# A change to a kernel

A Trainium2 kernel in Tile. Each change is traced through the code before it is run; then its result is given, and at the end why.

## The inputs

From the reference program:

~~~python
D_MODEL = 1024
BATCH = 1
SEQ = 512
DEPTH = 1
CTX_LEN = 256
GRID_W = 64
CHUNK = 128
ROWS_PER_CHUNK = CHUNK // GRID_W
EPS = 1e-6
SSD_HEAD_DIM = 64
SSD_HEADS = D_MODEL // SSD_HEAD_DIM
SSD_WIDTH = SSD_HEADS * SSD_HEAD_DIM
SSD_GROUPS = 4
SSD_STATE = 128
SSD_CONV = 3
DT_MIN = 0.001
DT_MAX = 0.1
GN = SSD_GROUPS * SSD_STATE
N_XBC = SSD_WIDTH + 2 * GN
N_SCAN = N_XBC + 2 * SSD_HEADS
MLP_WIDTH = D_MODEL
MLP_GROUP_DIM = 128
MLP_GROUPS = MLP_WIDTH // MLP_GROUP_DIM
N_IN = N_SCAN + SSD_WIDTH + 2 * MLP_WIDTH + 2 * D_MODEL
N_EXPERTS = 16
EXPERT_FF = D_MODEL
CAPACITY_FACTOR = 2
kernel_name = 'hybrid_ssd_gmlp_ecmoe_dit_prefix'
_first_inputs = setup_inputs
_narrow_inputs = setup_inputs
~~~

The reference program's inputs, by name, type and shape:

~~~text
x: float32 [1, 512, 1024]
c: float32 [1, 1024]
ctx: float32 [1, 256, 1024]
c_ctx: float32 [1024]
ada_w: float32 [1, 1024, 6144]
ada_b: float32 [1, 6144]
norm1_w: float32 [1, 1024]
norm2_w: float32 [1, 1024]
w_in: float32 [1, 1024, 7200]
conv_w: float32 [1, 3, 2048]
conv_b: float32 [1, 2048]
dt_bias: float32 [1, 2, 16]
a_log: float32 [1, 2, 16]
d_skip: float32 [1, 16]
ssd_norm_w: float32 [1, 1024]
sgu_ln_w: float32 [1, 1024]
sgu_ln_b: float32 [1, 1024]
w_s: float32 [1, 8, 128, 128]
b_s: float32 [1, 8, 128]
w_pa: float32 [1, 1024, 1024]
w_pb: float32 [1, 1024, 1024]
w_o: float32 [1, 1024, 1024]
router_w: float32 [1, 1024, 16]
w_gate: float32 [1, 16, 1024, 1024]
w_up: float32 [1, 16, 1024, 1024]
w_down: float32 [1, 16, 1024, 1024]
final_norm_w: float32 [1024]
~~~

## The kernel

This version passes the check below. Parts that the changes do not touch are left out, as marked.

~~~python
from contextlib import ExitStack
import concourse.bass as bass
import concourse.tile as tile
from concourse import mybir
from concourse._compat import with_exitstack
F32 = mybir.dt.float32
F32R = mybir.dt.float32r
BF = mybir.dt.bfloat16
I32 = mybir.dt.int32
I16 = mybir.dt.int16
AF = mybir.ActivationFunctionType
OP = mybir.AluOpType
PSUM = bass.MemoryType.PSUM
DRAM = bass.MemoryType.DRAM
EPS = 1e-6
GELU_C = 0.7978845608028654
GELU_K = 0.044715
NT = 4
NK = 8
NG = 4
NE = 16
NF = 7
NW = 6
AHEAD = 3
SEGB, RBB, EB, GQB = 2, 2, 2, 1
LAST = ((0, 512, 4), (512, 896, 4), (896, 1024, 4))
ONACT = (1, 3)
# ... lines 28 to 34 left out
):
    nc = tc.nc
    V, S, G, T = nc.vector, nc.scalar, nc.gpsimd, nc.tensor
    load = nc.sync.dma_start
    def dram(t, off, ap):
        return bass.AP(tensor=t.tensor, offset=t.offset + off, ap=ap)
    def row_bc(t, off=0, n=1024):
        return dram(t, off, [[0, 128], [1, n]])
    xr, outr = x.rearrange("b s d -> (b s) d"), out.rearrange("b s d -> (b s) d")
    cr = ctx_tok.rearrange("b s d -> (b s) d")
    W = w_in.rearrange("l k n -> (l k) n")
    ADA = ada_w.rearrange("l k n -> (l k) n")
    con = ctx.enter_context(tc.tile_pool(name="con", bufs=1))
    wp = ctx.enter_context(tc.tile_pool(name="wp", bufs=2))
    big = ctx.enter_context(tc.tile_pool(name="big", bufs=2))
    es_s = ExitStack()
    sp = es_s.enter_context(tc.tile_pool(name="sp", bufs=2))
    drp = ctx.enter_context(tc.tile_pool(name="drp", bufs=1, space=DRAM))
    es_mid, es_hl, es_xm, es_xmc = ExitStack(), ExitStack(), ExitStack(), ExitStack()
    mid = es_mid.enter_context(tc.tile_pool(name="mid", bufs=1, side="right"))
    hl = es_hl.enter_context(tc.tile_pool(name="hl", bufs=2, side="right"))
    xmp = es_xm.enter_context(tc.tile_pool(name="xmp", bufs=1, side="right"))
    xcp = es_xmc.enter_context(tc.tile_pool(name="xcp", bufs=1, side="right"))
    def wtile():
        return wp.tile([128, 2048], F32, name="w")
    def split(hi, lo, src, lo_eng=None):
        S.copy(hi, src)
        (lo_eng or V).tensor_sub(lo, src, hi.bitcast(F32))
    def wsplit(hi, lo, src, lo_eng=None):
        with tc.high_priority():
            split(hi, lo, src, lo_eng)
    jp = sp.tile([128, 128], I32, bufs=1)
    G.iota(jp, pattern=[[1, 128]], base=0, channel_multiplier=-1)
    ident = con.tile([128, 128], F32)
    V.tensor_scalar(ident, jp, 0.0, None, op0=OP.is_equal)
    vr = sp.tile([128, 128], F32, bufs=1)
    def rows(r0, t, off, n, way=nc.gpsimd):
        way.dma_start(vr[r0:r0 + n, :], dram(t, off, [[128, n], [1, 128]]))
# ... lines 73 to 76 left out
    xt = big.tile([128, NT, 1024], F32, name="F")
# ... lines 78 to 84 left out
    CW, CB, SNW, LNW, LNB = 40, 88, 104, 112, 120
    le = sp.tile([128, 128], F32, bufs=1)
    ge = sp.tile([128, 128], F32, bufs=1)
    lt = sp.tile([128, 128], F32, bufs=1)
    gt = sp.tile([128, 128], F32, bufs=1)
    ones = mid.tile([128, 128], F32)
    identr = mid.tile([128, 128], F32R)
    V.tensor_scalar(le, jp, 0.0, None, op0=OP.is_ge)
    V.tensor_scalar(ge, jp, 0.0, None, op0=OP.is_le)
    V.tensor_scalar(gt, jp, 0.0, None, op0=OP.is_lt)
    V.tensor_scalar(lt, jp, 0.0, None, op0=OP.is_gt)
    V.tensor_scalar(identr, jp, 0.0, None, op0=OP.is_equal)
    G.memset(ones, 1.0)
    jm = sp.tile([128, 32], I32, bufs=1)
    G.iota(jm, pattern=[[1, 32]], base=128, channel_multiplier=-1)
    V.tensor_scalar(jm, jm, 31, None, op0=OP.bitwise_and)
    sel32 = con.tile([128, 32], F32)
    V.tensor_scalar(sel32, jm, 0.0, None, op0=OP.is_equal)
    i16 = con.tile([16, 16], BF)
    V.tensor_scalar(i16, jm[:16, :16], 0.0, None, op0=OP.is_equal)
    alog = sp.tile([128, 32], F32, bufs=1)
    nc.gpsimd.dma_start(alog, row_bc(a_log, 0, 32))
    dtb = sp.tile([128, 1], F32, bufs=1)
    G.memset(dtb, 0.0)
    nc.gpsimd.dma_start(dtb[0:32, :], dram(dt_bias, 0, [[1, 32], [1, 1]]))
    dsk = sp.tile([128, NK], F32, bufs=1)
    for s in range(2):
        nc.gpsimd.dma_start(dsk[64 * s:64 * s + 64, :], dram(d_skip, s, [[0, 64], [2, NK]]))
    def rsqrt(o, v, scr, n):
        a, y = scr
        V.tensor_scalar(a.bitcast(I32), v.bitcast(I32), 1, None, op0=OP.logical_shift_right)
        V.tensor_scalar(y.bitcast(I32), a.bitcast(I32), -1.0, float(0x5F3759DF), op0=OP.mult, op1=OP.add)
        V.tensor_mul(a, y, y)
        V.tensor_mul(a, a, v)
        V.scalar_tensor_tensor(a, a, -10.0 / 3, a, op0=OP.add, op1=OP.mult)
        V.scalar_tensor_tensor(y, a, 5.0, y, op0=OP.add, op1=OP.mult)
        V.tensor_mul(a, y, y)
        V.scalar_tensor_tensor(a, a, -0.5 * 0.375 ** 3, v, op0=OP.mult, op1=OP.mult)
        V.scalar_tensor_tensor(o, a, 1.5 * 0.375, y, op0=OP.add, op1=OP.mult)
    def conv(pl, pc, m, dl, dc):
        w0, w1, w2 = (hv[:, CW + 16 * k + m:CW + 16 * k + m + 1] for k in range(3))
        b = hv[:, CB + m:CB + m + 1]
        for p, k, d in ((pl, 512, dl), (pc, 256, dc)):
            if p is None:
                continue
            tm = sp.tile([128, 512], F32, name="tm")[:, :k]
            S.activation(tm, p, AF.Identity, bias=b, scale=w1)
            V.scalar_tensor_tensor(tm[:, 1:k], p[:, 0:k - 1], w0, tm[:, 1:k], op0=OP.mult, op1=OP.add)
            V.scalar_tensor_tensor(tm[:, 0:k - 1], p[:, 1:k], w2, tm[:, 0:k - 1], op0=OP.mult, op1=OP.add)
            S.activation(d, tm, AF.Tanh)
            V.scalar_tensor_tensor(d, d, 1.0, tm, op0=OP.add, op1=OP.mult)
    es_p = ExitStack()
    ps = es_p.enter_context(tc.tile_pool(name="ps", bufs=4, space=PSUM))
    def acc():
        return ps.tile([128, 512], F32, name="acc")
    def aux():
        return ps.tile([128, 512], F32, name="aux")
    with tc.tile_pool(name="st", bufs=2) as st:
        vc = mid.tile([128, 128], F32)
        hv = sp.tile([128, 128], F32, bufs=1)
# ... lines 145 to 148 left out
        adc = sp.tile([128, NK], F32, bufs=1)
        V.tensor_scalar(adc, vc[:, 32:40], 1.0, None, op0=OP.add)
        scp = mid.tile([128, NK, 32], F32)
        V.memset(scp, 0.0)
        th = st.tile([128, 16], F32)
# ... lines 154 to 158 left out
        def load_ada(kt):
            aw[kt] = wtile() if kt % 2 else st.tile([128, 2048], F32, name="aw", bufs=1)
            a4 = aw[kt].rearrange("p (k s j) -> p k s j", k=NK, s=2)
            for s in range(2):
                load(a4[:, :, s, :], dram(ADA, s * 1024 + kt * 128, [[6144, 128], [6144 * 128, NK], [1, 128]]))
        def load_g0(kt):
            wr[kt] = st.tile([128, 512], F32, name="w0", bufs=AHEAD)
            r = slice(kt * 128, kt * 128 + 128)
            load(wr[kt][:, 0:256], W[r, 0:256])
            load(wr[kt][:, 256:384], W[r, 1024:1152])
            load(wr[kt][:, 384:512], W[r, 1536:1664])
        ct = st.tile([128, 4096], F32, bufs=1)
# ... lines 171 to 177 left out
        ss = st.tile([128, 6], F32)
        rr = st.tile([128, 6], F32)
        sc1 = st.tile([128, 6], F32)
        sc2 = st.tile([128, 6], F32)
        toks = [xt[:, t, :] for t in range(NT)] + [ct[:, t * 1024:(t + 1) * 1024] for t in range(2)]
        junk = st.tile([128, 1024], BF, bufs=1)
# ... lines 184 to 194 left out
        mod = sp.tile([128, NK, 4], F32, bufs=1)
        def gemv(kt):
# ... lines 197 to 201 left out
            ar = st.tile([128, 256], F32, name="ar")
# ... lines 203 to 212 left out
        xT = big.tile([128, NK, 512], F32, name="F")
# ... lines 214 to 226 left out
        xmh = xmp.tile([128, NK, 512], F32R, name="xmh")
        xml = xmp.tile([128, NK, 512], F32R, name="xml")
        xch = xcp.tile([128, NK, 256], F32R)
        xcl = xcp.tile([128, NK, 256], F32R)
# ... lines 231 to 233 left out
        def modulate(kt):
            if kt + AHEAD < NK:
                load_g0(kt + AHEAD)
            wh = hl.tile([128, 1024], F32R, name="wh")[:, :512]
            wl = hl.tile([128, 1024], F32R, name="wl")[:, :512]
            split(wh, wl, wr[kt])
            V.tensor_scalar(xT[:, kt, :], xT[:, kt, :], mod[:, kt, 2:3], mod[:, kt, 0:1], op0=OP.mult, op1=OP.add)
            split(xmh[:, kt, :], xml[:, kt, :], xT[:, kt, :])
            V.tensor_scalar(cT[:, kt, :], cT[:, kt, :], mod[:, kt, 3:4], mod[:, kt, 1:2], op0=OP.mult, op1=OP.add)
            split(xch[:, kt, :], xcl[:, kt, :], cT[:, kt, :])
            return wh, wl
        def project0(kt, wh, wl):
# ... lines 246 to 251 left out
            for b in range(3):
                bs = slice(b * 128, (b + 1) * 128)
                first = st_ and b < 2
                T.matmul(cslot[b], wh[:, bs], xch[:, kt, :], start=first, stop=False, skip_group_check=True)
                T.matmul(cslot[b], wh[:, bs], xcl[:, kt, :], start=False, stop=False, skip_group_check=True)
                T.matmul(cslot[b], wl[:, bs], xch[:, kt, :], start=False, stop=sp_, skip_group_check=True)
        pv = aux()
        T.transpose(pv[:, :128], vr, ident)
        V.tensor_copy(vc[:, 40:], pv[:, 40:128])
        V.tensor_scalar(hv[:, 40:], vc[:, 40:], 0.5, None, op0=OP.mult)
# ... lines 262 to 270 left out
        y = big.tile([128, NK, 512], F32, name="F")
        grp = {}
        def new_group(g):
            grp[g] = dict(
                BT=sp.tile([128, 512], F32, name="BT"), CT=sp.tile([128, 512], F32, name="CT"),
                xk=sp.tile([128, NT, 256], F32, name="xk"), bk=sp.tile([128, NT, 128], F32, name="bk"),
                xck=sp.tile([128, 2, 256], F32, name="xck"), bck=sp.tile([128, 2, 128], F32, name="bck"))
            return grp[g]
        def to_tokens(src, csrc, dst, cdst):
            p = aux()
            for t in range(NT):
                T.transpose(p[:, t * 128:(t + 1) * 128], src[:, t * 128:(t + 1) * 128], ident)
            S.copy(dst, p.rearrange("p (t n) -> p t n", t=NT))
            p = aux()
            for t in range(2):
                T.transpose(p[:, t * 128:(t + 1) * 128], csrc[:, t * 128:(t + 1) * 128], ident)
            V.tensor_copy(cdst, p[:, :256].rearrange("p (t n) -> p t n", t=2))
        def finish(g, kind, pl, pc):
            d = grp[g]
            m = (2 * g, 2 * g + 1, 8 + g, 12 + g)[kind]
            dl = (y[:, 2 * g, :], y[:, 2 * g + 1, :], d["BT"], d["CT"])[kind]
            cx = sp.tile([128, 256], F32, name="cx") if kind < 3 else None
            conv(pl, pc, m, dl, cx)
            if kind < 2:
                cs = slice(kind * 128, kind * 128 + 128)
                to_tokens(dl, cx, d["xk"][:, :, cs], d["xck"][:, :, cs])
            elif kind == 2:
                to_tokens(dl, cx, d["bk"], d["bck"])
        new_group(0)
        for b in range(4):
            finish(0, b, acc0[b], cslot[b] if b < 3 else None)
    es_d = ExitStack()
    sd = es_d.enter_context(tc.tile_pool(name="sd", bufs=2))
    def hl_tile(a, b):
        return [hl.tile([128, 1024], F32R, name=n)[:, :a * b].rearrange("p (a b) -> p a b", a=a) for n in ("wh", "wl")]
    def block(p, wh, wl, rh, rl):
        for kt in range(NK):
            T.matmul(p, wh[:, kt, :], rh[:, kt, :], start=kt == 0, stop=False)
            T.matmul(p, wh[:, kt, :], rl[:, kt, :], start=False, stop=False)
            T.matmul(p, wl[:, kt, :], rh[:, kt, :], start=False, stop=kt == NK - 1)
    def w_cols(src, c0, n):
        return dram(src, c0, [[src.shape[1], 128], [128 * src.shape[1], NK], [1, n]])
    scr = sd.tile([128, 2, 512], F32, name="seg", bufs=SEGB).rearrange("p a b -> p (a b)")
    dtw = scr[:, :256].rearrange("p (k n) -> p k n", k=NK)
    load(dtw, w_cols(W, 2048, 32))
    scr = sd.tile([128, 2, 512], F32, name="seg", bufs=SEGB).rearrange("p a b -> p (a b)")
    dth = scr[:, :768]
    for o, n, parts in ((0, 512, (xT,)), (512, 256, (xch.bitcast(F32), xcl.bitcast(F32)))):
        p = acc()[:, :n]
        ops = [(k, a) for k in (0, 4) for a in parts]
        for i, (k, a) in enumerate(ops):
            for q in range(4):
                T.matmul(p[32 * q:32 * q + 32, :], dtw[:, k + q, :], a[:, k + q, :],
# ... lines 324 to 326 left out
    for t in range(6):
        T.matmul(p[:, 32 * t:32 * t + 32], dth[:, 128 * t:128 * t + 128], sel32, start=True, stop=True)
    dt = sp.tile([128, 6, 32], F32, bufs=1)
    dA = sp.tile([128, 6, 32], F32, bufs=1)
    w2 = sp.tile([128, 6, 32], F32, bufs=1)
    cd = sp.tile([128, 6, 32], F32, bufs=1)
    cum = sp.tile([128, NT, 32], F32, bufs=1)
    scr = sd.tile([128, 2, 512], F32, name="seg", bufs=SEGB).rearrange("p a b -> p (a b)")
    da, db, dc, de = (scr[:, 192 * k:192 * k + 192] for k in range(4))
    V.tensor_copy(da, p[:, :192])
    V.scalar_tensor_tensor(db, da, -1.0, da, op0=OP.mult, op1=OP.max)
    S.activation(db, db, AF.Exp, scale=-1.0)
    V.tensor_scalar(dc, db, 2.0, None, op0=OP.add)
# ... lines 340 to 345 left out
    V.scalar_tensor_tensor(de, de, 1.0, db, op0=OP.add, op1=OP.mult)
    V.tensor_scalar(da, da, 0.0, None, op0=OP.max)
    V.scalar_tensor_tensor(dt.rearrange("p t h -> p (t h)"), de, 2.0, da, op0=OP.mult, op1=OP.add)
    S.activation(alog, alog, AF.Exp)
# ... lines 350 to 352 left out
    pe3 = p[:, 128:320].rearrange("p (t h) -> p t h", h=32)
    for s, (cu, en) in enumerate(((le, gt), (ge, lt))):
        h = slice(16 * s, 16 * s + 16)
        T.matmul(pc3[:, :, h], cu, dA[:, 0:NT, h], start=True, stop=True)
        T.matmul(pe3[:, :, h], en, dA[:, :, h], start=True, stop=True)
    T.matmul(p[:, 320:512], ones, dA.rearrange("p t h -> p (t h)"), start=True, stop=True)
    V.tensor_copy(cum, pc3)
    S.activation(w2, pe3, AF.Exp)
# ... lines 361 to 363 left out
    for t in range(NT):
        T.transpose(p[:32, 128 * t:128 * t + 128], cum[:, t, :], ident)
    scr = sd.tile([128, 2, 512], F32, name="seg", bufs=SEGB)
    V.tensor_scalar(scr[:32, 0, :], p[:32, :], -1.0, None, op0=OP.mult)
    cumd = drp.tile([32, 512], F32)
    load(cumd, scr[:32, 0, :])
    def cum_rows(m):
        rf = sd.tile([128, 2, 512], F32, name="seg", bufs=SEGB)
        rb = sd.tile([128, 2, 512], F32, name="rb", bufs=RBB)
# ... lines 373 to 375 left out
        E = []
        for s in range(2):
            e = sd.tile([128, 512], F32, name=f"E{s}", bufs=EB)
# ... lines 379 to 384 left out
    def bc4(a, n):
        return a[:, :, :, None].to_broadcast([128, a.shape[1], 4, n])
    def ssd_group(g):
# ... lines 388 to 390 left out
        for t in range(NT):
            ts_ = slice(t * 128, t * 128 + 128)
            T.matmul(cb[:, ts_], d["BT"][:, ts_], d["CT"][:, ts_], start=True, stop=True)
        H = []
        for s in range(2):
            hs = slice(16 * s + 4 * g, 16 * s + 4 * g + 4)
            xw = sd.tile([128, NT, 256], F32, name="xw")
            G.tensor_mul(xw[:, 0:2].rearrange("p t (h q) -> p t h q", h=4),
                         d["xck"].rearrange("p t (h q) -> p t h q", h=4), bc4(w2[:, 4:6, hs], 64))
            p = aux().rearrange("p (t n) -> p t n", t=2)
            for t in range(2):
                T.matmul(p[:, t, :], d["bck"][:, t, :], xw[:, t, :], start=True, stop=True)
            hin = sd.tile([128, NT, 256], F32, name="hin")
            H.append(hin)
            def cdb(t):
                return cd[:, t, hs, None].to_broadcast([128, 4, 64])
            def h4(a):
                return a.rearrange("p (h q) -> p h q", h=4)
            i0, o0 = (0, 1) if s == 0 else (1, 0)
            first = 0 if s == 0 else 3
            V.tensor_mul(h4(hin[:, first, :]), h4(p[:, i0, :]), cdb(4 + o0))
            V.tensor_add(hin[:, first, :], hin[:, first, :], p[:, o0, :])
            xw = sd.tile([128, NT, 256], F32, name="xw")
            t0 = 0 if s == 0 else 1
            G.tensor_mul(xw[:, 0:3].rearrange("p t (h q) -> p t h q", h=4),
                         d["xk"][:, t0:t0 + 3].rearrange("p t (h q) -> p t h q", h=4), bc4(w2[:, t0:t0 + 3, hs], 64))
            order = (0, 1, 2) if s == 0 else (3, 2, 1)
            p = None
            for k, t in enumerate(order):
                if k != 1:
                    p = aux().rearrange("p (t n) -> p t n", t=2)
                j = k % 2 if k < 2 else 0
                T.matmul(p[:, k % 2, :], d["bk"][:, t, :], xw[:, t - t0, :], start=True, stop=True)
                if k == 0:
                    continue
                for kk in ((0, 1) if k == 1 else (2,)):
                    tt = order[kk]
                    nx = tt + 1 if s == 0 else tt - 1
                    V.tensor_mul(h4(hin[:, nx, :]), h4(hin[:, tt, :]), cdb(tt))
                    V.tensor_add(hin[:, nx, :], hin[:, nx, :], p[:, kk % 2, :])
            yield
        cbm = []
        for s, mask in enumerate((le, ge)):
            q = sd.tile([128, 512], F32, name=f"cb{s}", bufs=1)
# ... lines 435 to 437 left out
        for b in range(2):
# ... lines 439 to 442 left out
            gq = sd.tile([128, 2, 512], F32, name="gq", bufs=GQB)
            for hh in range(2):
                h = 2 * m + hh
                for t in range(NT):
                    ts_ = slice(t * 128, t * 128 + 128)
                    a, q = seg[:, hh, ts_], gq[:, hh, ts_]
                    S.activation(a, a, AF.Identity, bias=cum[:, t, h:h + 1])
                    V.scalar_tensor_tensor(a, rb[:, hh, ts_], cum[:, t, h + 16:h + 17], a, op0=OP.add, op1=OP.max)
                    S.activation(q, cbm[1][:, ts_], AF.Copy, scale=dt[:, t, h + 16:h + 17])
                    V.scalar_tensor_tensor(q, cbm[0][:, ts_], dt[:, t, h:h + 1], q, op0=OP.mult, op1=OP.add)
# ... lines 453 to 458 left out
            for t in range(NT):
                ts_ = slice(t * 128, t * 128 + 128)
                for hh in range(2):
                    q = slice(64 * (2 * b + hh), 64 * (2 * b + hh) + 64)
                    T.matmul(py[64 * hh:64 * hh + 64, ts_], d["xk"][:, t, q], seg[:, hh, ts_], start=True, stop=True)
            V.scalar_tensor_tensor(y[:, m, :], y[:, m, :], dsk[:, m:m + 1], py, op0=OP.mult, op1=OP.add)
            for s in range(2):
# ... lines 466 to 468 left out
                for t in range(NT):
                    ts_ = slice(t * 128, t * 128 + 128)
                    T.matmul(po[:, ts_], H[s][:, t, 128 * b:128 * b + 128], d["CT"][:, ts_], start=True, stop=True)
                V.tensor_mul(e, e, po)
                G.tensor_add(y[:, m, :], y[:, m, :], e)
                yield
    def steps(gen, n):
        for _ in range(n):
            next(gen, None)
    def group_weights():
        for g in range(1, NG):
            for part in range(2):
                w = wtile().rearrange("p (k n) -> p k n", k=NK)
                if part == 0:
                    load(w, w_cols(W, 256 * g, 256))
                else:
                    load(w[:, :, 0:128], w_cols(W, 1024 + 128 * g, 128))
                    load(w[:, :, 128:256], w_cols(W, 1536 + 128 * g, 128))
                for b in range(2):
                    wh, wl = hl_tile(NK, 128)
                    wsplit(wh, wl, w[:, :, b * 128:(b + 1) * 128], G if part and b else None)
                    yield g, 2 * part + b, wh, wl
    def ahead(gen):
        cur = next(gen)
        for n in gen:
            yield cur
            cur = n
        yield cur
    scans = ssd_group(0)
    for g, kind, wh, wl in ahead(group_weights()):
        if kind == 0:
            new_group(g)
        pl = acc()
        block(pl, wh, wl, xmh, xml)
        pc = None
        if kind < 3:
            pc = acc()[:, :256]
            block(pc, wh, wl, xch, xcl)
        finish(g, kind, pl, pc)
        steps(scans, 3)
        if kind == 3:
            steps(scans, 99)
            scans = ssd_group(g)
    def token_major(src, n0, lh, ll, evac, wt=lambda nb: wtile()):
        def weights():
            for nb in range(4):
                w = wt(nb).rearrange("p (k n) -> p k n", k=NK)
                load(w, w_cols(src, n0 + 256 * nb, 256))
                for kh in range(2):
                    wh, wl = hl_tile(4, 256)
                    wsplit(wh, wl, w[:, 4 * kh:4 * kh + 4, :])
                    yield nb, kh, wh, wl
        for nb, kh, wh, wl in ahead(weights()):
            if kh == 0:
                pp = [acc()[:, :256] for _ in range(NT)]
            for t in range(NT):
                for k in range(4):
                    kt = 4 * kh + k
                    a = slice(128 * t, 128 * t + 128)
                    T.matmul(pp[t], lh[:, kt, a], wh[:, k, :], start=kt == 0, stop=False)
                    T.matmul(pp[t], ll[:, kt, a], wh[:, k, :], start=False, stop=False)
                    T.matmul(pp[t], lh[:, kt, a], wl[:, k, :], start=False, stop=kt == NK - 1)
                if kh == 1:
                    evac(nb, t, pp[t])
            yield
    def gelu2(o, p, a):
        S.activation(a, p, AF.Square)
        V.tensor_scalar(a, a, GELU_C * GELU_K, GELU_C, op0=OP.mult, op1=OP.add)
        V.tensor_mul(a, a, p)
        S.activation(o, a, AF.Tanh)
        V.scalar_tensor_tensor(o, o, 1.0, p, op0=OP.add, op1=OP.mult)
    vt = big.tile([128, NT, 1024], F32, name="F")
    bn = sp.tile([128, NT, 2, 6], F32, bufs=1)
    def v_out(nb, t, p):
        a = sp.tile([128, 512], F32, name="tm")[:, :256]
        gelu2(vt[:, t, 256 * nb:256 * nb + 256], p, a)
        if nb % 2:
            V.bn_stats(bn[:, t, nb // 2, :], vt[:, t, 256 * nb - 256:256 * nb + 256])
    for _ in token_major(W, 4128, xmh, xml, v_out):
        steps(scans, 2)
    steps(scans, 99)
    mv = sp.tile([128, NT, 2], F32, bufs=1)
    r4 = sp.tile([128, 3, NT], F32, bufs=1)
    vv = sp.tile([128, NT], F32, bufs=1)
# ... lines 553 to 563 left out
    def expert_slots():
        while True:
            for _ in range(5):
                yield first()
            for _ in range(NW):
                yield etile()
            for _ in range(2):
                yield wtile()
            for _ in range(NF):
                yield ep.tile([128, 2048], F32, name="f", bufs=NF)
    def chunks(pr):
        if pr < NE // 2 - 1:
            return ((0, 512, 4), (512, 1024, 4))
        return LAST
    def expert_pieces():
        slots = expert_slots()
        for pr in range(NE // 2):
            cuts = [(m, 2 * i, 2, 0, 1024) for m in range(2) for i in range(4)]
            cuts += [(2, k, nk, c0, c1) for c0, c1, nk in chunks(pr) for k in range(0, NK, nk)]
            for m, k, nk, c0, c1 in cuts:
                for e in (2 * pr, 2 * pr + 1):
                    w = next(slots)
                    w = w[:, :nk * (c1 - c0)].rearrange("p (k n) -> p k n", k=nk)
                    load(w, dram(exw[m], (e * 1024 + k * 128) * 1024 + c0,
                                 [[1024, 128], [128 * 1024, nk], [1, c1 - c0]]))
                    yield w
    pieces = expert_pieces()
    queue = []
    def fetch(n):
        while len(queue) < n:
            w = next(pieces, None)
            if w is None:
                return
            queue.append(w)
    def piece():
        fetch(1)
        w = queue.pop(0)
        fetch(6 + NW + NF)
        return w
    e0 = ctx.enter_context(tc.tile_pool(name="e0", bufs=5))
    def first():
        return e0.tile([128, 2048], F32, name="e")
    tabs, sums, stage = first(), first(), first()
    es_g = ExitStack()
    gp = es_g.enter_context(tc.tile_pool(name="gp", bufs=2))
    def tmp(name, n=512):
        return gp.tile([128, 512], F32, name=name)[:, :n]
    def R(name):
        return gp.tile([128, NK, 512], F32R, name=name, bufs=1)
    def cols(src, c0):
        w = None
        for m in range(NK):
            if m % 2 == 0:
                w = wtile().rearrange("p (k n) -> p k n", k=NK)
                load(w, w_cols(src, c0 + 128 * m, 256))
            wh, wl = hl_tile(NK, 128)
            wsplit(wh, wl, w[:, :, 128 * (m % 2):128 * (m % 2) + 128])
            yield m, wh, wl
    modd = drp.tile([4, 1024], F32)
    def modulation(i):
        a = sums[:, :1024]
        for k in range(NK):
# ... lines 626 to 628 left out
            if k == 0:
                V.tensor_scalar(a, w, sc, None, op0=OP.mult)
            else:
                V.scalar_tensor_tensor(a, w, sc, a, op0=OP.mult, op1=OP.add)
            yield
# ... lines 634 to 637 left out
        for k in range(4):
            T.matmul(p[32 * k:32 * k + 32, :], ones[:, 0:32], a[:, 256 * k:256 * k + 256], start=True, stop=True)
        S.copy(b[:, 256:512], p)
        for k in range(4):
            load(modd[i - 2:i - 1, 256 * k:256 * k + 256], b[32 * k:32 * k + 1, 256:512])
    def modulations():
        for i in (2, 3, 4, 5):
            yield from modulation(i)
# ... lines 646 to 652 left out
    for h in range(2):
        p = aux()
        hs = slice(4 * h, 4 * h + 4)
        for k in range(4):
            T.transpose(p[:, 128 * k:128 * k + 128], wsr[:, 4 * h + k, :], ident)
        S.copy(wst[:, hs, :], p.rearrange("p (k n) -> p k n", k=4))
        p = aux()
        T.matmul(p, ones, wst[:, hs, :].rearrange("p k n -> p (k n)"), start=True, stop=True)
        for k in range(4):
            m = 4 * h + k
# ... lines 663 to 665 left out
    for m, wh, wl in ahead(cols(W, 3104)):
        pu = acc()
        block(pu, wh, wl, xmh, xml)
        ut = tmp("t2")
        gelu2(ut, pu, tmp("t0"))
        pm = aux()
        for t in range(NT):
            T.matmul(pm[:, 128 * t:128 * t + 128], vt[:, t, 128 * m:128 * m + 128], wst[:, m, :],
                     start=True, stop=True)
        a = tmp("t0")
        V.scalar_tensor_tensor(a.rearrange("p (t i) -> p t i", t=NT), pm.rearrange("p (t i) -> p t i", t=NT),
                               vc[:, LNW + m:LNW + m + 1], bsb[:, m, None, :].to_broadcast([128, NT, 128]),
                               op0=OP.mult, op1=OP.add)
        V.scalar_tensor_tensor(a, a, 0.5, ut, op0=OP.mult, op1=OP.mult)
        split(sgh[:, m, :], sgl[:, m, :], a)
        steps(mods, 1)
    mb = big.tile([128, NK, 512], F32, name="F")
    def pairs(ga_, wa):
        for (m, gh, gl), w in zip(ga_, wa):
            yield m, True, gh, gl
            yield m, False, w[1], w[2]
    for m, is_gate, wh, wl in ahead(pairs(cols(W, 6176), cols(w_pb.rearrange("l k n -> (l k) n"), 0))):
        p = acc()
        if is_gate:
            block(p, wh, wl, xmh, xml)
            tb = tmp("t0")
            S.activation(tb, p, AF.Tanh, scale=0.5)
        else:
            block(p, wh, wl, sgh, sgl)
            V.scalar_tensor_tensor(mb[:, m, :], tb, 1.0, p, op0=OP.add, op1=OP.mult)
        steps(mods, 1)
    ga = gp.tile([128, NK, 512], F32, bufs=1)
    for m, wh, wl in ahead(cols(W, 2080)):
        pz = acc()
        block(pz, wh, wl, xmh, xml)
        a = tmp("t0")
        S.activation(a, pz, AF.Tanh, scale=0.5)
        V.scalar_tensor_tensor(a, a, 1.0, y[:, m, :], op0=OP.add, op1=OP.mult)
        V.tensor_mul(y[:, m, :], a, pz)
        g, b = m // 2, ga[:, 4 + m // 2, :]
        if m % 2 == 0:
            S.activation(b, y[:, m, :], AF.Square)
        else:
            S.activation(a, y[:, m, :], AF.Square)
            G.tensor_add(b, b, a)
# ... lines 711 to 714 left out
    for g in range(NG):
        T.matmul(pss[32 * g:32 * g + 32, :], ones[:, 0:32], ga[:, 4 + g, :], start=True, stop=True)
    va, r0, r1, r2 = tmp("t0"), tmp("t1"), tmp("t2"), tmp("t0")
    V.tensor_scalar(va, pss, 1.0 / 256, 4 * EPS, op0=OP.mult, op1=OP.add)
    rsqrt(r2, va, (r0, r1), 512)
    rh = gp.tile([128, 512], F32R, bufs=1)
    rl = gp.tile([128, 512], F32R, bufs=1)
# ... lines 722 to 727 left out
    for g in range(NG):
        p = aux()
        one = identr[:, 32 * g:32 * g + 1].to_broadcast([128, 128])
        T.matmul(p, one, rh, start=True, stop=False)
        T.matmul(p, one, rl, start=False, stop=True)
        for m in (2 * g, 2 * g + 1):
            a = tmp("t0")
            V.scalar_tensor_tensor(a, y[:, m, :], vc[:, SNW + m:SNW + m + 1], p, op0=OP.mult, op1=OP.mult)
            split(sdh[:, m, :], sdl[:, m, :], a)
    x2 = big.tile([128, NT, 1024], F32, name="F")
    for t in range(NT):
        load(x2[:, t, :], xr[t * 128:(t + 1) * 128, :])
    mgh = xmp.tile([128, NK, 512], F32R, name="xmh")
    mgl = xmp.tile([128, NK, 512], F32R, name="xml")
    for m, wh, wl in ahead(cols(w_pa.rearrange("l k n -> (l k) n"), 0)):
        p = acc()
        block(p, wh, wl, sdh, sdl)
        a = tmp("t0")
        V.scalar_tensor_tensor(a, ga[:, m, :], 1.0, p, op0=OP.add, op1=OP.mult)
        V.tensor_add(a, a, mb[:, m, :])
        split(mgh[:, m, :], mgl[:, m, :], a)
    es_g.close()
    rp = ctx.enter_context(tc.tile_pool(name="rp", bufs=1))
    ew = ctx.enter_context(tc.tile_pool(name="ew", bufs=NW))
    def etile():
        return ew.tile([128, 2048], F32, name="e")
    def half(name, n=512):
        return rp.tile([128, 512], F32, name=name)[:, :n]
    def full(name, bufs=1):
        return rp.tile([128, 1024], F32, name=name, bufs=bufs)
    g1b = full("m0")
    load(g1b, modd[0:1, :].to_broadcast([128, 1024]))
    V.tensor_scalar(g1b, g1b, 0.5, None, op0=OP.mult)
    mrow = half("t1")[:32, :128]
    load(mrow[0:16, :], modd[1:3, :].rearrange("a (k n) -> (a k) n", n=128))
    for k, a in enumerate((norm2_w, final_norm_w)):
        load(mrow[16 + 8 * k:24 + 8 * k, :], dram(a, 0, [[128, 8], [1, 128]]))
    mcol = rp.tile([128, 32], F32, bufs=1)
    rw = mid.tile([128, 256], F32, name="rw").rearrange("p (k n) -> p k n", k=NK)
    V.memset(rw, 0.0)
    load(rw[:, :, 0:16], dram(router_w, 0, [[16, 128], [128 * 16, NK], [1, 16]]))
    lshift = rp.tile([128, 16], F32, bufs=1)
    def router_weights():
        p = aux()
        T.transpose(p[:, 0:32], mrow, ident[:32, :32])
        V.tensor_copy(mcol, p[:, 0:32])
        V.scalar_tensor_tensor(mcol[:, 8:16], mcol[:, 8:16], 1.0, mcol[:, 16:24], op0=OP.add, op1=OP.mult)
    def router_shift():
        p = aux()
        for k in range(NK):
            g = slice(32 * (k % 4), 32 * (k % 4) + 32)
            T.matmul(p[g, 0:1], rw[:, k, :], mcol[:, k:k + 1], start=k < 4, stop=k > 3)
        a = half("t0", 1)
        V.tensor_copy(a, p[:, 0:1])
        p = aux()
        T.matmul(p[:, 0:16], a.to_broadcast([128, 128]), sel32[:, 0:16], start=True, stop=True)
        V.tensor_copy(lshift, p[:, 0:16])
        V.tensor_mul(rw, rw, mcol[:, 8:16, None].to_broadcast([128, NK, 32]))
    places = rp.tile([128, 64], I16, bufs=1)
    G.iota(places, pattern=[[1, 64]], base=1, channel_multiplier=0)
    h = big.tile([128, NT, 1024], F32, name="F")
    ssq = rp.tile([128, NT, 4], F32, bufs=1)
    def residual(nb, t, p):
        cs = slice(256 * nb, 256 * nb + 256)
        a = half("t0", 256)
        V.tensor_mul(a, p, g1b[:, cs])
        V.tensor_add(h[:, t, cs], a, x2[:, t, cs])
        S.activation(a, h[:, t, cs], AF.Square, accum_out=ssq[:, t, nb:nb + 1])
    pl = aux()
    def logits(nb):
        at = full("m1").rearrange("p (k n) -> p k n", k=2)
        for k in (2 * nb, 2 * nb + 1):
            p = aux()
            for t in range(NT):
                T.transpose(p[:, 128 * t:128 * t + 128], h[:, t, 128 * k:128 * k + 128], ident)
            S.copy(at[:, k % 2, :], p)
        for k in (2 * nb, 2 * nb + 1):
            for t in range(NT):
                T.matmul(pl[:, 16 * t:16 * t + 16], at[:, k % 2, 128 * t:128 * t + 128], rw[:, k, 0:16],
                         start=k + t == 0, stop=k == NK - 1, skip_group_check=True)
    for i, _ in enumerate(token_major(w_o.rearrange("l k n -> (l k) n"), 0, mgh, mgl, residual,
                                        lambda nb: etile() if nb > 1 else wtile())):
        if i in {0: 6, 1: 7, 2: 8, 3: 9}:
            fetch({0: 6, 1: 7, 2: 8, 3: 9}[i])
        if i == 0:
            router_weights()
        elif i == 1:
            router_shift()
            before = half("t1").bitcast(BF)[:, :896]
            steps_ = half("t0").bitcast(I16)[:, :896]
            G.iota(steps_, pattern=[[1, 896]], base=-384, channel_multiplier=-1)
            V.tensor_scalar(before, steps_, 0.0, -2.0 ** -60, op0=OP.is_le, op1=OP.mult)
        elif i % 2 == 0:
            logits(i // 2 - 1)
    logits(3)
    es_xm.close()
    es_hl.close()
    es_mid.close()
    ep = ctx.enter_context(tc.tile_pool(name="ep", bufs=2, side="right"))
    fetch(7 + NW + NF)
    aff = rp.tile([128, NT, 16], F32, name="aff")
    rst = rp.tile([128, 8, NT], F32, name="rst")
    best = rp.tile([16, 8], F32, bufs=1)
    q = [rst[:, k, :] for k in range(8)]
    V.tensor_reduce(q[0], ssq, axis=mybir.AxisListType.X, op=OP.add)
    V.tensor_scalar(q[0], q[0], 1.0 / 1024, EPS, op0=OP.mult, op1=OP.add)
    rsqrt(q[1], q[0], (q[2], q[3]), NT)
    for t in range(NT):
        V.scalar_tensor_tensor(aff[:, t, :], pl[:, 16 * t:16 * t + 16], q[1][:, t:t + 1], lshift,
                               op0=OP.mult, op1=OP.add)
    def bc16(a):
        return a[:, :, None].to_broadcast([128, NT, 16])
    V.tensor_reduce(q[4], aff, axis=mybir.AxisListType.X, op=OP.max)
    V.tensor_sub(aff, aff, bc16(q[4]))
    S.activation(aff, aff, AF.Exp)
    V.tensor_reduce(q[5], aff, axis=mybir.AxisListType.X, op=OP.add)
    V.reciprocal(q[6], q[5])
    V.tensor_mul(aff, aff, bc16(q[6]))
    av = rp.tile([128, NT, 2], F32, bufs=1)
    rank = rp.tile([128, NT, 2], F32, bufs=1)
    V.tensor_scalar(av, aff[:, :, 0:2], 2.0 ** 100, None, op0=OP.mult)
    rows_ = [acc() for _ in range(2)]
    for e in range(2):
        for t in range(NT):
            T.transpose(rows_[e][:, 128 * t:128 * t + 128], av[:, t, e:e + 1].to_broadcast([128, 128]), ident)
    p = aux()
    for t in range(NT):
        T.transpose(p[:16, 128 * t:128 * t + 128], aff[:, t, :], ident)
    for t in range(NT):
        S.activation(x2[:, t, :], h[:, t, :], AF.Copy, scale=q[1][:, t:t + 1])
    junk = half("t0").bitcast(BF)[:, :512]
    for e in range(2):
        for t in range(NT):
            V.scalar_tensor_tensor(junk, rows_[e], av[:, t, e:e + 1], before[:, 384 - 128 * t:896 - 128 * t],
                                   op0=OP.subtract, op1=OP.is_gt, accum_out=rank[:, t, e:e + 1])
    es_p.close()
    pw = ctx.enter_context(tc.tile_pool(name="pw", bufs=2, space=PSUM))
    g2k = full("m0")
    load(g2k, modd[3:4, :].to_broadcast([128, 1024]))
    def pick(ks):
        ot = ep.tile([128, NT, 128], F32, name="ot", bufs=1)
        V.tensor_tensor(ot.rearrange("p t (e s) -> p t e s", e=2), ks[:, :, :, None].to_broadcast([128, NT, 2, 64]),
                        places[:, None, None, :].to_broadcast([128, NT, 2, 64]), op=OP.is_equal)
        return ot
    xg, ot = full("m1").rearrange("p (k n) -> p k n", k=NK), pick(rank)
    work = half("t1")[:16, :]
    V.max(best, p[:16, :])
    V.match_replace(work, best, p[:16, :], -1.0)
    for i in range(7):
        V.max(best, work)
        V.match_replace(work, best, work, -1.0)
    cc = half("t0")[:16, :].bitcast(BF)
    count, chosen = cc[:, :512], cc[:, 512:]
    V.tensor_scalar(chosen, work, 0.0, None, op0=OP.is_lt)
    V.tensor_tensor_scan(count, chosen, chosen, 0.0, op0=OP.add, op1=OP.max)
    pt = pw.tile([128, 512], F32, name="x")
    for k, a in enumerate((chosen, count)):
        for t in range(NT):
            T.matmul(pt[:, 64 * k + 16 * t:64 * k + 16 * t + 16], a[:, 128 * t:128 * t + 128], i16,
                     start=True, stop=True)
    slott = rp.tile([128, NT, 16], F32, bufs=1)
    st_ = slott.rearrange("p t e -> p (t e)")
    S.copy(st_, pt[:, :64])
    V.tensor_mul(st_, st_, pt[:, 64:128])
    def route(pr, ot):
        p = pw.tile([128, 512], F32, name="x")
        for t in range(NT):
            T.matmul(p[:, 0:2], ot[:, t, :], aff[:, t, 2 * pr:2 * pr + 2], start=t == 0, stop=t == NT - 1)
        gi = ep.tile([128, 1], F32, name="gi")
        for e in range(2):
            V.tensor_scalar(gi[64 * e:64 * e + 64, :], p[64 * e:64 * e + 64, e:e + 1], 0.5, None, op0=OP.mult)
        p = pw.tile([128, 512], F32, name="x")
        for t in range(NT):
            T.transpose(p[:, 128 * t:128 * t + 128], ot[:, t, :], ident)
        oh = ep.tile([128, 512], F32, name="ot", bufs=1)
        S.copy(oh, p)
        return oh, gi
    def channels(xt_, ot, ks):
        p = pw.tile([128, 512], F32, name="x")
        for j, k in enumerate(ks):
            o = p[:, 128 * j:128 * j + 128]
            for t in range(NT):
                T.matmul(o, x2[:, t, 128 * k:128 * k + 128], ot[:, t, :], start=t == 0, stop=t == NT - 1)
            S.activation(xt_[:, k, :], o, AF.Identity, scale=mcol[:, 8 + k:9 + k], bias=mcol[:, k:k + 1])
    def tokens():
        return full("m1").rearrange("p (k n) -> p k n", k=NK)
    def project(name, op, ready=None):
        p = pw.tile([128, 2, 512], F32, name=name, bufs=1)
        for kp in range(4):
            if ready:
                ready(kp)
            w = [piece() for _ in range(2)]
            for k in range(2):
                kt = 2 * kp + k
                for hf in range(2):
                    for e in range(2):
                        T.matmul(p[64 * e:64 * e + 64, hf, :], op[:, kt, 64 * e:64 * e + 64],
                                 w[e][:, k, 512 * hf:512 * hf + 512], start=kt == 0, stop=kt == NK - 1)
        return p
    fin = rp.tile([128, 8, NT], F32, name="rst")
    q = [fin[:, k, :] for k in range(8)]
    def ready(kp):
        channels(xg, ot, (2 * kp, 2 * kp + 1))
    for pr in range(NE // 2):
        last = pr == NE // 2 - 1
        pg = project("pg", xg, None if pr else ready)
        oh, gi = route(pr, ot)
        gs = [half("t0"), half("t1")]
        for hf in range(2):
            S.activation(gs[hf], pg[:, hf, :], AF.Tanh, scale=0.5)
            V.scalar_tensor_tensor(gs[hf], gs[hf], 1.0, pg[:, hf, :], op0=OP.add, op1=OP.mult)
        pu = project("pu", xg)
        ht = full("m1").rearrange("p (k n) -> p k n", k=NK)
        for hf in range(2):
            b = gs[hf]
            V.tensor_mul(b, b, pu[:, hf, :])
            p = pw.tile([128, 512], F32, name="x")
            for k in range(4):
                T.transpose(p[:, 128 * k:128 * k + 128], b[:, 128 * k:128 * k + 128], ident)
            S.copy(ht[:, 4 * hf:4 * hf + 4, :], p.rearrange("p (k n) -> p k n", k=4))
        def down(c0, c1, nk, between=None):
            pd = pw.tile([128, 512], F32, name="pd", bufs=2)[:, :c1 - c0]
            for k0 in range(0, NK, nk):
                if k0 and between:
                    between()
                w = [piece() for _ in range(2)]
                for k in range(nk):
                    kt = k0 + k
                    for e in range(2):
                        T.matmul(pd[64 * e:64 * e + 64, :], ht[:, kt, 64 * e:64 * e + 64], w[e][:, k, :],
                                 start=kt == 0, stop=kt == NK - 1)
            return pd
        def evac(name, c0, c1, pd):
            a = half(name, c1 - c0)
            V.scalar_tensor_tensor(a, pd, gi[:, 0:1], g2k[:, c0:c1], op0=OP.mult, op1=OP.mult)
            return a
        def scatter(c0, c1, a):
            for t in range(NT):
                p = pw.tile([128, 512], F32, name="x")[:, :c1 - c0]
                T.matmul(p, oh[:, 128 * t:128 * t + 128], a, start=True, stop=True)
                V.tensor_add(h[:, t, c0:c1], h[:, t, c0:c1], p)
        def banks(i):
            if i == len(LAST) - 1:
                p = pw.tile([128, 512], F32, name="x").rearrange("p (t n) -> p t n", t=NT)
                return [p[:, t, :] for t in range(NT)]
            pp = [pw.tile([128, 2, 512], F32, name=n, bufs=1) for n in ("pg", "pu")]
            return [pp[t // 2][:, t % 2, :] for t in range(NT)]
        def scatter_last(i, a):
            c0, c1, _ = LAST[i]
            pp = banks(i)
            for t in range(NT):
                T.matmul(pp[t][:, :c1 - c0], oh[:, 128 * t:128 * t + 128], a, start=True, stop=True)
            for t in range(NT):
                hc = h[:, t, c0:c1]
                V.tensor_add(hc, hc, pp[t][:, :c1 - c0])
                j = junk[t % 2][:, :c1 - c0]
                if i == 2 and t % 2:
                    V.scalar_tensor_tensor(j, hc, 1.0, hc, op0=OP.mult, op1=OP.mult, accum_out=q[i][:, t:t + 1])
                else:
                    S.activation(j, hc, AF.Square, accum_out=q[i][:, t:t + 1])
                if i == 0:
                    G.tensor_mul(hc, hc, fnw[:, c0:c1])
        if last:
            (a0, a1, ak), (b0, b1, bk), (c0, c1, ck) = LAST
            ya = evac("t0", a0, a1, down(a0, a1, ak))
            fnw = ep.tile([128, 2048], F32, name="f", bufs=NF)[:, :1024]
            junk = [ep.tile([128, 2048], F32, name="f", bufs=NF) for _ in range(2)]
            def between():
                for hf in range(2):
                    p = pw.tile([128, 512], F32, name="x")
                    for k in range(4):
                        f = mcol[:, 24 + 4 * hf + k:25 + 4 * hf + k]
                        T.matmul(p[:, 128 * k:128 * k + 128], f.to_broadcast([128, 128]), ident,
                                 start=True, stop=True)
                    S.copy(fnw[:, 512 * hf:512 * hf + 512], p)
                scatter_last(0, ya)
            yb = evac("t1", b0, b1, down(b0, b1, bk, between))
            yc = evac("t0", c0, c1, down(c0, c1, ck))
            scatter_last(1, yb)
            V.tensor_add(q[0], q[0], q[1])
# ... lines 1008 to 1010 left out
            continue
        (a0, a1, ak), (b0, b1, bk) = chunks(pr)
        ya = evac("t0", a0, a1, down(a0, a1, ak))
        pd = down(b0, b1, bk)
        scatter(a0, a1, ya)
        scatter(b0, b1, evac("t1", b0, b1, pd))
        xg, ot = tokens(), pick(slott[:, :, 2 * pr + 2:2 * pr + 4])
        for k in (0, 4):
            channels(xg, ot, range(k, k + 4))
# ... lines 1020 to 1027 left out
_INS = ['x', 'c', 'ctx', 'c_ctx', 'ada_w', 'ada_b', 'norm1_w', 'norm2_w', 'w_in', 'conv_w', 'conv_b', 'dt_bias',
        'a_log', 'd_skip', 'ssd_norm_w', 'sgu_ln_w', 'sgu_ln_b', 'w_s', 'b_s', 'w_pa', 'w_pb', 'w_o', 'router_w',
        'w_gate', 'w_up', 'w_down', 'final_norm_w']
_OUTS = [((1, 512, 1024), 'float32')]
def kernel(**inputs):
# ... lines 1033 to 1036 left out
    from concourse.bass_utils import run_bass_kernel_spmd as _run
    nc = _bacc.Bacc("TRN2", target_bir_lowering=False, num_devices=1)
    arrays, args = {}, []
    for name in _INS:
        a = _np.ascontiguousarray(inputs[name])
        arrays[f"in_{name}_dram"] = a
        args.append(nc.dram_tensor(f"in_{name}_dram", a.shape, _mybir.dt.from_np(a.dtype), kind="ExternalInput").ap())
    for i, (shape, dtype) in enumerate(_OUTS):
        dt = _mybir.dt.from_np(_np.dtype(dtype))
        args.append(nc.dram_tensor(f"out_{i}_dram", shape, dt, kind="ExternalOutput").ap())
# ... lines 1047 to 1052 left out
~~~

## The check

Each version is built for the chip and then run in the instruction-level simulator with its race detector on. The run must end, and the outputs must be finite and agree with the reference within bounds. A version can fail by a data race, a semaphore race, a deadlock, NaN or inf, wrong values, a read of memory that it has not written, or a refusal by the build. The simulator fills memory that was never written with NaN and refuses most reads of bytes that still belong to an earlier tile. Tile gives a tile its slot at its first write; tiles of one tag take their slots in the order in which the code first writes them, while other ready work may be reordered; a deadlock over slots is found when the kernel is built. The race detector takes semaphore waits and drains, with what follows from them, as order. Queue order serves between TensorE's matmuls and transposes, except in the row-tile case below; on another engine it does not order a compute instruction's write after an earlier compute instruction's read, whatever the distance. It also counts as data races, when nothing orders them, two engines on one PSUM bank and 32-partition quadrant, reads included; two matmuls from different row tiles of one tiling mode into one bank and quadrant; and two Pool instructions in which different Q7 cores both read or both write the same 16 partitions, the cores being counted from each operand's start partition. A wait on an engine's compute instruction covers its earlier compute instructions. Most reads of SBUF or PSUM bytes last written under another tensor's name are refused, padding included.

## Change 1, to the kernel above

~~~diff
--- before.py
+++ after.py
@@ -793,7 +793,7 @@
         V.tensor_mul(a, p, g1b[:, cs])
         V.tensor_add(h[:, t, cs], a, x2[:, t, cs])
         S.activation(a, h[:, t, cs], AF.Square, accum_out=ssq[:, t, nb:nb + 1])
-    pl = aux()
+    pl, pt = aux(), aux()
     def logits(nb):
         at = full("m1").rearrange("p (k n) -> p k n", k=2)
         for k in (2 * nb, 2 * nb + 1):
@@ -802,9 +802,19 @@
                 T.transpose(p[:, 128 * t:128 * t + 128], h[:, t, 128 * k:128 * k + 128], ident)
             S.copy(at[:, k % 2, :], p)
         for k in (2 * nb, 2 * nb + 1):
+            if nb == 3:
+                for t in range(NT):
+                    T.matmul(pt[:, 16 * t:16 * t + 16], at[:, k % 2, 128 * t:128 * t + 128], rw[:, k, 0:16],
+                             start=False, stop=k == NK - 1, skip_group_check=True)
+            else:
+                g = slice(32 * (k % 4), 32 * (k % 4) + 32)
+                T.matmul(pl[g, :], rw[:, k, :], at[:, k % 2, :], start=nb < 2, stop=k in (2, 3, 4, 5))
+        if nb == 2:
+            a = half("t0")
+            S.copy(a, pl)
             for t in range(NT):
-                T.matmul(pl[:, 16 * t:16 * t + 16], at[:, k % 2, 128 * t:128 * t + 128], rw[:, k, 0:16],
-                         start=k + t == 0, stop=k == NK - 1, skip_group_check=True)
+                T.matmul(pt[:, 16 * t:16 * t + 16], a[:, 128 * t:128 * t + 128], sel32[:, 0:16],
+                         start=t == 0, stop=False, skip_group_check=True)
     for i, _ in enumerate(token_major(w_o.rearrange("l k n -> (l k) n"), 0, mgh, mgl, residual,
                                         lambda nb: etile() if nb > 1 else wtile())):
         if i in {0: 6, 1: 7, 2: 8, 3: 9}:
@@ -833,7 +843,7 @@
     V.tensor_scalar(q[0], q[0], 1.0 / 1024, EPS, op0=OP.mult, op1=OP.add)
     rsqrt(q[1], q[0], (q[2], q[3]), NT)
     for t in range(NT):
-        V.scalar_tensor_tensor(aff[:, t, :], pl[:, 16 * t:16 * t + 16], q[1][:, t:t + 1], lshift,
+        V.scalar_tensor_tensor(aff[:, t, :], pt[:, 16 * t:16 * t + 16], q[1][:, t:t + 1], lshift,
                                op0=OP.mult, op1=OP.add)
     def bc16(a):
         return a[:, :, None].to_broadcast([128, NT, 16])
@@ -850,9 +860,6 @@
     for e in range(2):
         for t in range(NT):
             T.transpose(rows_[e][:, 128 * t:128 * t + 128], av[:, t, e:e + 1].to_broadcast([128, 128]), ident)
-    p = aux()
-    for t in range(NT):
-        T.transpose(p[:16, 128 * t:128 * t + 128], aff[:, t, :], ident)
     for t in range(NT):
         S.activation(x2[:, t, :], h[:, t, :], AF.Copy, scale=q[1][:, t:t + 1])
     junk = half("t0").bitcast(BF)[:, :512]
@@ -870,25 +877,30 @@
                         places[:, None, None, :].to_broadcast([128, NT, 2, 64]), op=OP.is_equal)
         return ot
     xg, ot = full("m1").rearrange("p (k n) -> p k n", k=NK), pick(rank)
-    work = half("t1")[:16, :]
-    V.max(best, p[:16, :])
-    V.match_replace(work, best, p[:16, :], -1.0)
-    for i in range(7):
-        V.max(best, work)
-        V.match_replace(work, best, work, -1.0)
-    cc = half("t0")[:16, :].bitcast(BF)
-    count, chosen = cc[:, :512], cc[:, 512:]
-    V.tensor_scalar(chosen, work, 0.0, None, op0=OP.is_lt)
-    V.tensor_tensor_scan(count, chosen, chosen, 0.0, op0=OP.add, op1=OP.max)
-    pt = pw.tile([128, 512], F32, name="x")
-    for k, a in enumerate((chosen, count)):
+    def places_of():
+        p = pw.tile([128, 512], F32, name="x")
         for t in range(NT):
-            T.matmul(pt[:, 64 * k + 16 * t:64 * k + 16 * t + 16], a[:, 128 * t:128 * t + 128], i16,
-                     start=True, stop=True)
-    slott = rp.tile([128, NT, 16], F32, bufs=1)
-    st_ = slott.rearrange("p t e -> p (t e)")
-    S.copy(st_, pt[:, :64])
-    V.tensor_mul(st_, st_, pt[:, 64:128])
+            T.transpose(p[:16, 128 * t:128 * t + 128], aff[:, t, :], ident)
+        work = half("t1")[:16, :]
+        V.max(best, p[:16, :])
+        V.match_replace(work, best, p[:16, :], -1.0)
+        for i in range(7):
+            V.max(best, work)
+            V.match_replace(work, best, work, -1.0)
+        cc = half("t0")[:16, :].bitcast(BF)
+        count, chosen = cc[:, :512], cc[:, 512:]
+        V.tensor_scalar(chosen, work, 0.0, None, op0=OP.is_lt)
+        V.tensor_tensor_scan(count, chosen, chosen, 0.0, op0=OP.add, op1=OP.max)
+        pt = pw.tile([128, 512], F32, name="x")
+        for k, a in enumerate((chosen, count)):
+            for t in range(NT):
+                T.matmul(pt[:, 64 * k + 16 * t:64 * k + 16 * t + 16], a[:, 128 * t:128 * t + 128], i16,
+                         start=True, stop=True)
+        slott = rp.tile([128, NT, 16], F32, bufs=1)
+        st_ = slott.rearrange("p t e -> p (t e)")
+        S.copy(st_, pt[:, :64])
+        V.tensor_mul(st_, st_, pt[:, 64:128])
+        return slott
     def route(pr, ot):
         p = pw.tile([128, 512], F32, name="x")
         for t in range(NT):
@@ -936,6 +948,8 @@
         for hf in range(2):
             S.activation(gs[hf], pg[:, hf, :], AF.Tanh, scale=0.5)
             V.scalar_tensor_tensor(gs[hf], gs[hf], 1.0, pg[:, hf, :], op0=OP.add, op1=OP.mult)
+        if pr == 0:
+            slott = places_of()
         pu = project("pu", xg)
         ht = full("m1").rearrange("p (k n) -> p k n", k=NK)
         for hf in range(2):
~~~

### Trace

**1. The diff, hunk by hunk.**
- a) `pl, pt = aux(), aux()`: a second long-lived PSUM tile of tag "aux", pool ps, bufs=4.
- b) `logits`: for nb 0 to 2, matmuls into `pl[g, :]` in four column quadrants. At nb==2 a copy of `pl` into `half("t0")` and a fold through `sel32` into `pt`. At nb==3, token-major matmuls into `pt`.
- c) `aff` reads `pt` in place of `pl`.
- d) The `aff` transposes into an "aux" bank before `es_p.close()` go.
- e) Top-k, count and `slott` move into `places_of()`, which takes two "x" tiles in pool pw (bufs=2), `half("t1")`, `half("t0")` and `slott`.
- f) `places_of()` is called at pr == 0, between the `gs` writes and `pu = project("pu", xg)`.

**2. PSUM count for a).** Tags "acc" and "aux" have four banks each, eight in all, and this does not change. `pl` and `pt` hold two of four "aux" slots. `router_weights`, `router_shift` and `logits` each need one further bank at a time, so two rotating slots serve them. `pt` is first written at nb==2, and every "aux" tile requested after it must respect code order of first writes, which by then places it after `logits(2)`'s transposes; nothing written earlier waits for `pt`. This part finds its space.

**3. Are the flags on `pl` right?** k=0,1 (nb=0) and k=2,3 (nb=1) go to quadrants 0 to 3 with start true. k=4,5 (nb=2) go to quadrants 0 and 1 with start false. Stops fall at k=2,3,4,5, so each quadrant's group closes once. The Trainium skill's PSUM page says that a start clears the bits only of the bank and quadrants written, so k=1 leaves quadrant 0 alone. Output is [32, 512], one bank; the stationary operand is [128, 32] and the moving one [128, 512]. All contract over 128 partitions, so no two row tiles are involved. All 128 partitions of `pl` are written before `S.copy(a, pl)`.

**4. Does the fold give the logits?** `sel32[p, j]` is one where (128 + j - p) & 31 is 0, hence j = p mod 32. `a[:, 128*t:...]` as the stationary operand has 128 tokens; the product sums the four quadrants' row j for j below 16. Output is [128 tokens, 16]. At nb==2, t=0 has start true and clears the bank's bits; t=1..3 find clear bits and overwrite. At nb==3, k=6 and k=7 add to set bits, and `stop` comes at k=7. k=0..5 come through the fold and k=6,7 directly, eight in total. The values agree with the former sum.

**5. Slots used by `logits` at nb==2.** `half("t0")` in rp has bufs=1. Its previous holders are `residual`'s short-lived `a` tiles and `steps_`, consumed by `before`. Its own readers are the four fold matmuls, which need only `pt` and `sel32`. The next `residual` tile waits for those. `before` keeps "t1", and no "t1" tile is requested in between. No cycle here.

**6. Hunk c) and names.** `aff` reads all 64 written columns of `pt`, whole 16-wide blocks, after `logits(3)`. Inside `places_of`, `pt` and `p` are locals, so the outer `pt` is untouched. `slott` is assigned at pr==0, ahead of `pick(slott[:, :, 2:4])` at the end of that trip. `best`, `i16` and `aff` are alive then. The V.max operand in PSUM is a single PSUM input, as before.

**7. Who holds "t0" and "t1" when `places_of()` is reached?** `gs = [half("t0"), half("t1")]` is written by `S.activation(gs[hf], pg[:, hf, :], AF.Tanh, scale=0.5)` and the line after it. Pool rp has bufs=1 and `half` takes the tag from its name, so each tag has one slot. The `gs` tiles are still wanted afterwards: `b = gs[hf]`, `V.tensor_mul(b, b, pu[:, hf, :])`, then `T.transpose(p[:, 128 * k:128 * k + 128], b[:, 128 * k:128 * k + 128], ident)`. So slot "t1" is free only after the four transposes at hf=1, and "t0" only after those at hf=0.

Inside `places_of`, `work = half("t1")[:16, :]` is first written by `V.match_replace(work, best, p[:16, :], -1.0)` and needs "t1". `cc = half("t0")` is first written through `chosen` and needs "t0".

**8. Can reordering save it?** The question is whether the later `gs` readers can be issued before `work` is written. `project("pu", xg)` needs `xg` and the weight pieces, not `places_of`; it may run ahead, and so may `V.tensor_mul(b, b, pu...)`. The transposes need a further `pw.tile([128, 512], F32, name="x")`. Tag "x" around this point, in code order:
- `route`: X1 (gates), X2 (transposed `ot`);
- `places_of`: X3 (`p`), X4 (`pt`);
- hf=0: X5, hf=1: X6.

First writes within a tag keep code order, so X5 comes after X4's first write. X4 is first written by `T.matmul(pt[...], a[:, ...], i16, ...)` with k=0, whose `a` is `chosen`.

**9. The chain closed.** X5 waits for X4's first write. X4 waits for `chosen`. `chosen` waits both for `work`, which waits for slot "t1", and for slot "t0". Slot "t0" is released by the hf=0 transposes, which write X5. Slot "t1" is released by the hf=1 transposes, which write X6, after X5. Thus X5 waits on itself. No engine choice or timing removes an edge.

**10. Does the deleted position explain why the parent escapes?** Formerly `work` and `cc` were written before the `gs` tiles of pr=0 in tag order, and their readers did not depend on `gs`. The hunk inverts that order while keeping the single buffers.

**11. Remaining places.** `places` is untouched, and `slott` at [128, 64] fp32 keeps its size, so SBUF does not grow. Removing `p` from ps leaves `rows_` and `pt` in banks whose reads end before pw reuses them, which slot tracking covers. Lines 1008 to 1010 and 1020 to 1027 are left out and lie after the cycle.

**12. Weighing.** The new logits path traces correct in shape, flags and value. The certain fault is the slot cycle of step 9, present on every schedule and met while the kernel is being built, before any simulated instruction. The forecast is a deadlock over tags "t0", "t1" and "x" at pr == 0.

Verdict before the run: it deadlocks (chance of passing: 3 in 100).

### Result

The version deadlocked.

~~~text
DeadlockException: Deadlock detected!
Tile t1_5816 (needed by I-5818, InstMatchReplace from kernel.py::886) is waiting for a slot of tag 't1' (without tag= or offset=, a tile's tag is its name) of pool 'rp' (bufs=1); all of that tag's slots are held by t1_5806.
Tile f_5915 (needed by I-5916, InstDMACopy from kernel.py::587) is waiting for a slot of tag 'f' (without tag= or offset=, a tile's tag is its name) of pool 'ep' (bufs=7); all of that tag's slots are held by f_5631, f_5633, f_5635, f_5637, f_5885, f_5887, f_5913.
Tile e_5942 (needed by I-5943, InstDMACopy from kernel.py::587) is waiting for a slot of tag 'e' (without tag= or offset=, a tile's tag is its name) of pool 'e0' (bufs=5); all of that tag's slots are held by e_5711, e_5732, e_5734, e_5755, e_5757.
Tile e_6048 (needed by I-6049, InstDMACopy from kernel.py::587) is waiting for a slot of tag 'e' (without tag= or offset=, a tile's tag is its name) of pool 'ew' (bufs=6); all of that tag's slots are held by e_5778, e_5780, e_5849, e_5851, e_5861, e_5863.
Tile w_6106 (needed by I-6107, InstDMACopy from kernel.py::587) is waiting for a slot of tag 'w' (without tag= or offset=, a tile's tag is its name) of pool 'wp' (bufs=2); all of that tag's slots are held by w_5873, w_5875.
If the tiles on a line above must be live at the same time, raise bufs= for their tag or give some of them another tag.
  line 1061, in kernel: with _tile.TileContext(nc) as tc:
~~~

## Trying a fix

Steps 7 to 9 of the trace found this. The first line of the message is their "t1" wait: t1_5816 is `work`, needed by I-5818, the `match_replace`, and t1_5806 is the live `gs[1]`. The "f", "e" and "w" lines are queued weight loads behind it.

~~~diff
--- before.py
+++ after.py
@@ -945,10 +945,10 @@
         pg = project("pg", xg, None if pr else ready)
         oh, gi = route(pr, ot)
+        if pr == 0:
+            slott = places_of()
         gs = [half("t0"), half("t1")]
         for hf in range(2):
             S.activation(gs[hf], pg[:, hf, :], AF.Tanh, scale=0.5)
             V.scalar_tensor_tensor(gs[hf], gs[hf], 1.0, pg[:, hf, :], op0=OP.add, op1=OP.mult)
-        if pr == 0:
-            slott = places_of()
         pu = project("pu", xg)
         ht = full("m1").rearrange("p (k n) -> p k n", k=NK)
~~~

The first writes of `work` and `cc` now precede those of both `gs` tiles, and their readers need only `aff`, `i16` and the two "x" tiles of `places_of`. Those follow the two of `route`, whose readers need no `gs`. No tile or byte is added. The top-k still follows the first gate projection. What remains is a fault that the build stop hid, chiefly in the new logits path, whose flags and fold recount correctly. Chance of passing: 88 in 100.

The patched version passed the check.

The run confirms that both single slots are free when `gs` is first written, and that no fault hidden by the build stop fails the check; the patched version was not run on a chip. It cures the deadlock. It gives up a place for the top-k behind the `gs` writes, which now wait for it. "their readers need only `aff`, `i16`" leaves out `best`, which changes nothing. No other place needs mending.

## Why change 1 failed

The deciding rule is the one stated for Tile: tiles of one tag are first written in code order. A slot of "t0" or "t1" could therefore come free only through "x" tiles queued behind one that needed that same slot. Before the change, `work` and `cc` were written and read before the first `gs`, and no reader of theirs needed `gs`. The patched version restores that order inside pr == 0.

On a chip. The build stops while the instructions are being ordered, so no program exists and nothing reaches a chip.

The trace in hindsight. The forecast was right. Steps 7 to 9 decided it. The message confirms the "t1" wait at the match-replace; it does not print the "x" edge, which rests on the tag-order rule.

Step 5 is incomplete where it says "Its previous holders are `residual`'s short-lived `a` tiles and `steps_`": `router_shift` also takes `a = half("t0", 1)`. That tile is read by one matmul before `steps_`, so the conclusion stands.

The patched version keeps the `pl` and `pt` logits path unchanged, which settles the questions of steps 2 to 5 for the check. No step of the cycle rests on left-out lines.

To carry over. When a block that allocates tiles is moved between the write and the last read of other tiles that hold all the slots of one of its tags, list what releases each slot, and check whether that release waits for the moved block, either through its results or through a later tile of a tag that the block also uses, since first writes within a tag keep code order.
